# A change to a kernel

A Trainium2 kernel in raw Bass. Each change is traced through the code before it is run; then its result is given, and at the end why.

## The inputs

From the reference program:

~~~python
D_MODEL = 1024
BATCH = 1
SEQ = 1024
DEPTH = 1
DEC_BATCH = 8
DEC_SEQ = 1
PAST_LEN = 8192
PAGE_SIZE = 128
D_MIX = D_MODEL
C_A = D_MIX // 2
C_B = D_MIX - C_A
HEAD_A = 64
H_A = C_A // HEAD_A
LORA_DECAY = 32
LORA_AAA = 32
LORA_GATE = 96
N_SHIFT = 3 * C_A + LORA_DECAY + LORA_AAA + LORA_GATE
N_IN = N_SHIFT + 2 * C_B
SPLIT_A = (C_A, 2 * C_A, 3 * C_A, 3 * C_A + LORA_DECAY, 3 * C_A + LORA_DECAY + LORA_AAA)
CONV_W = 4
LRU_BLOCKS = 8
LRU_BW = C_B // LRU_BLOCKS
LRU_C = 8.0
N_GROUPS = 4
EXP_PER_GROUP = 4
N_EXPERTS = N_GROUPS * EXP_PER_GROUP
TOP_K = 2
D_EXPERT = 256
ALPHA = (2 * DEPTH) ** 0.25
BETA = (8 * DEPTH) ** -0.25
LN_EPS = 1e-5
GN_EPS = 64e-5
kernel_name = "hymba_rwkv7_rglru_hmoe_deepnorm_step"
~~~

The reference program's inputs, by name, type and shape:

~~~text
x_prompt: float32 [1, 1024, 1024]
x_sample: float32 [8, 1, 1024]
c_prompt: float32 [1, 1024]
c_sample: float32 [8, 1024]
state_wkv: float32 [1, 8, 8, 64, 64]
state_shift: float32 [1, 8, 1024]
state_conv: float32 [1, 8, 3, 512]
state_lru: float32 [1, 8, 512]
w_ada: float32 [1, 1024, 6144]
b_ada: float32 [1, 6144]
w_in: float32 [1, 1024, 2720]
mu_shift: float32 [1, 1696]
w0: float32 [1, 512]
w_decay_up: float32 [1, 32, 512]
a0: float32 [1, 512]
w_a_up: float32 [1, 32, 512]
w_g_up: float32 [1, 96, 512]
k_k: float32 [1, 512]
k_a: float32 [1, 512]
r_k: float32 [1, 8, 64]
lnx_gain: float32 [1, 512]
lnx_bias: float32 [1, 512]
conv_w: float32 [1, 4, 512]
conv_b: float32 [1, 512]
w_rgate: float32 [1, 8, 64, 64]
b_rgate: float32 [1, 512]
w_igate: float32 [1, 8, 64, 64]
b_igate: float32 [1, 512]
lru_lambda: float32 [1, 512]
w_out: float32 [1, 1024, 1024]
ln1_gain: float32 [1, 1024]
ln1_bias: float32 [1, 1024]
w_router_group: float32 [1, 1024, 4]
b_router_group: float32 [1, 4]
w_router_expert: float32 [1, 1024, 16]
b_router_expert: float32 [1, 16]
w_exp_gate: float32 [1, 16, 1024, 256]
w_exp_up: float32 [1, 16, 1024, 256]
w_exp_down: float32 [1, 16, 256, 1024]
ln2_gain: float32 [1, 1024]
ln2_bias: float32 [1, 1024]
~~~

## The kernel

This version passes the check below. Parts that the changes do not touch are left out, as marked.

~~~python
from contextlib import ExitStack
import numpy as np
import concourse.bass as bass
from concourse import mybir
ALU = mybir.AluOpType
ACT = mybir.ActivationFunctionType
F32 = mybir.dt.float32
I32 = mybir.dt.int32
U32 = mybir.dt.uint32
AX_X = mybir.AxisListType.X
P = 128
D_MODEL = 1024
# ... lines 13 to 21 left out
GRP = 256
# ... lines 23 to 25 left out
ALPHA = 2 ** 0.25
# ... lines 27 to 29 left out
COLS = [(0, 348), (348, 348), (696, 344)]
# ... lines 31 to 51 left out
def build(nc, x_all, c_t, shift_t, wkv0, conv0, lru0, state_conv, w_ada, b_ada, w_in, w_lo, prm, mu_lo,
# ... lines 53 to 60 left out
    with ExitStack() as ctx:
# ... lines 62 to 65 left out
        ps = ctx.enter_context(nc.psum_tensor("ps", [P, 8, 512], F32))
# ... lines 67 to 84 left out
        before = take(P)
# ... lines 86 to 102 left out
        S = v3(take(2 * HEAD), 2)
# ... lines 104 to 156 left out
        g_ = names("gram_b", "gram_k", "gram_d", "turned", "akv_mm", "u_mm", "w_mm", "z_mm", "rt_mm",
                   "bb_ready", "dt_out", "ak_out", "d_out", "tok_out", "akv_out", "solved",
                   "u_out", "w_out", "z_out", "rh_out", "tt_out", "y_out", "y_mm")
# ... lines 160 to 163 left out
        s_zero = sem("s_zero")
# ... lines 165 to 253 left out
        class Grp:
            def __init__(self, g):
                o = (0, 8448)[g]
                self.c0 = g * GRP
# ... lines 258 to 274 left out
                self.rh = take(256)
                self.u_flat = take(512)
                self.u = self.u_flat.rearrange("p (w a h t) -> p w a h t", w=2, a=2, h=2)
            def bank(self, i):
                return ps[:, self.b + i, :]
        grp = [Grp(0), Grp(1)]
# ... lines 281 to 379 left out
        V, A, T, G = nc.vector, nc.scalar, nc.tensor, nc.gpsimd
        HV = {**h, **g_, **samp}
# ... lines 382 to 649 left out
        def _(pe):
# ... lines 651 to 680 left out
            def project_chunk(n, c, lhs, rows, amid=None):
                c0, w = COLS[c]
# ... lines 683 to 688 left out
                for k in range(KC):
                    if k == KC // 2 and amid:
                        amid(c)
                    mm = T.matmul(ps[0:rows, c, 0:w], lhs(k), hT[:, k, c0:c0 + w],
# ... lines 693 to 712 left out
            for c in range(3):
                c0, w = COLS[c]
                pe.wait_ge(win_out, c + 1)
                for m in range(2):
                    for g in range(4):
                        k = 2 * g + m
                        mm = T.matmul(ps[32 * g:32 * g + 32, c, 0:w], wlo[:, k, 128:160], hT[:, k, c0:c0 + w],
# ... lines 720 to 723 left out
            for c in range(3):
                c0, w = COLS[c]
                pe.wait_ge(win_out, 3 + c + 1)
                T.matmul(ps[0:32, 3 + c, 0:w], fold_lo, pad4[:, PAD + c0:PAD + c0 + w], start=True,
# ... lines 728 to 730 left out
            for j in range(NJ):
# ... lines 732 to 799 left out
                for hf in range(2):
                    it = 2 * j + hf
                    t0 = PAD + hf * HALF
                    AR0, AR1, bb, k2, Bh, Kh, eP, rkp = kept[hf]
                    AR = ARs[hf]
                    def heads():
                        for a in range(2):
                            for hh in range(2):
                                yield hh, a, slice(HEAD * hh, HEAD * hh + HEAD)
                    def stage(g, name, waits, products, last=True):
                        gi = 2 * it + g
                        for w in waits:
                            pe.wait_ge(HV[w], gi + 1)
                        for out, lhs, rhs in products:
                            mm = T.matmul(out, lhs, rhs, start=True, stop=True)
                        if last:
                            mm.then_inc(HV[name], 1)
                    def zunit(g, b):
                        return grp[g].bank(b).rearrange("p (w a h t) -> p w a h t", w=2, a=2, h=2)
                    def toks(g, a):
                        return slice(grp[g].c0 + P * a, grp[g].c0 + P * a + P)
                    def grams(m, n, g, src):
                        q = grp[g]
                        for hh, a, r in heads():
                            mm = T.matmul(q.bank(2 * n + hh)[:, 256 * a:256 * a + 256], src[r, toks(g, a)],
                                          ARs[m][r, :, toks(g, a)], start=True, stop=True)
                        mm.then_inc(HV[("gram_b", "gram_k")[n]], 1)
                    if hf == 0:
                        grams(0, 0, 0, bb)
                        grams(0, 0, 1, bb)
                        grams(0, 1, 0, k2)
                    else:
                        pe.wait_ge(HV["y_roots"], 2 * it)
                        grams(1, 0, 1, bb)
                        pe.wait_ge(HV["half_done"], it)
                    grams(hf, 1, 1, k2)
                    def turn(m, g):
                        q = grp[g]
                        AR0_, Bh_, Kh_ = kept[m][0], kept[m][4], kept[m][5]
                        v0 = PAD + m * HALF + q.c0
                        pe.wait_ge(HV["ak_out"], 4 * j + 2 * m + g + 1)
                        for a in range(2):
                            for b_, o, src in ((2, 0, AR0_[:, toks(g, a)]), (2, 256, Kh_[:, toks(g, a)]),
                                               (3, 0, pv[:, v0 + P * a:v0 + P * a + P]),
                                               (3, 256, Bh_[:, toks(g, a)])):
                                mm = T.transpose(q.bank(b_)[:, o + P * a:o + P * a + P], src, ident)
                        mm.then_inc(HV["turned"], 1)
                    for g in range(hf, 2):
                        turn(hf, g)
                    for g in range(2):
                        q = grp[g]
                        stage(g, "akv_mm", ("tok_out",),
                              [(q.bank(3)[:, P * a + HEAD * hh:P * a + HEAD * hh + HEAD], q.ak[:, hh, a, 0, :],
                                q.vtok[:, a, HEAD * hh:HEAD * hh + HEAD]) for hh, a, r in heads()])
                    pe.wait_ge(p_in, 80 * (j + 1))
                    for g in range(2):
                        q = grp[g]
                        stage(g, "u_mm", ("dt_out", "akv_out"),
                              [(zunit(g, 0)[:, :, a, hh], pinv(hf, g)[:, hh, a], q.z[:, :, a, hh]) for hh, a, r in heads()])
                    for g in range(2):
                        q = grp[g]
                        stage(g, "w_mm", ("u_out",),
                              [(zunit(g, 1)[:, :, a, hh], q.dtg[:, hh, a, 0, :], q.u[:, :, a, hh]) for hh, a, r in heads()])
                    for g in range(2):
                        q = grp[g]
                        stage(g, "z_mm", ("w_out",),
                              [(zunit(g, 2)[:, :, a, hh], pinv(hf, g)[:, hh, a], q.z[:, :, a, hh]) for hh, a, r in heads()])
                    for g in range(2):
                        q = grp[g]
                        stage(g, "rt_mm", ("z_out",),
                              [(q.bank(0)[r, P * a:P * a + P], q.z[:, 0, a, hh, :], q.dtg[:, hh, a, 1, :])
                               for hh, a, r in heads()] +
                              [(q.bank(2 + c)[r, HEAD * a:HEAD * a + HEAD], q.zt[HEAD * c:HEAD * c + HEAD, 0, a, r],
                                q.btok[HEAD * c:HEAD * c + HEAD, a, r]) for hh, a, r in heads() for c in range(2)], False)
                        for a in range(2):
                            for last, left, right in ((False, q.btok, q.zt[:, 1]), (True, q.ktok, q.vtok)):
                                for hh in range(2):
                                    r = slice(HEAD * hh, HEAD * hh + HEAD)
                                    for c in range(2):
                                        t_ = slice(HEAD * c, HEAD * c + HEAD)
                                        mm = T.matmul(q.bank(2 + c)[r, 128 + HEAD * a:128 + HEAD * a + HEAD],
# ... lines 881 to 891 stand in the diff
                    def state_step(g, n):
                        q = grp[g]
# ... lines 894 to 900 stand in the diff
                        if cur:
                            pe.wait_ge(state_out, cur)
                        out = q.bank(0)[:, 256 + HEAD * (n % 2):256 + HEAD * (n % 2) + HEAD]
                        for hh in range(2):
# ... lines 905 to 932 stand in the diff
                    T.matmul(bank[4], blk_mean, Y, start=True, stop=True).then_inc(HV["y_turns"], 1)
                    if hf and j < NJ - 1:
                        keys_chunk(j + 1, 1)
                    pe.wait_ge(HV["y_roots"], 2 * it + 1)
                    for n in range(4):
                        mm = T.matmul(bank[5][:, 2 * n:2 * n + 2], tmp[:, P * n:P * n + P], one_head(blk_mean),
                                      start=True, stop=True)
                    mm.then_inc(HV["y_turns"], 1)
                    if hf == 0:
                        turn(1, 0)
                    if hf and j < NJ - 1:
                        keys_chunk(j + 1, 2)
                    pe.wait_ge(HV["y_sums"], 2 * it + 2)
                    for n in range(4):
                        for hh in range(2):
                            mm = T.matmul(bank[7][HEAD * hh:HEAD * hh + HEAD, P * n:P * n + P],
                                          gnorm[:, 2 * n + hh:2 * n + hh + 1].to_broadcast([P, HEAD]), ident,
                                          start=True, stop=True)
                    mm.then_inc(HV["y_turns"], 1)
            pe.wait_ge(HV["half_done"], 2 * NJ)
            for b_, lhs, rhs in ((4, w_up, pwd), (5, a_up, pad_), (6, g_up, pgd)):
                for j in range(NJ):
                    mm = T.matmul(bank[b_][:, DEC * j:DEC * j + DEC], lhs[:, P * j:P * j + P],
                                  rhs[:, PAD + SEQ:PAD + NTOK], start=True, stop=True)
            mm.then_inc(SAMP["s_up"][0], 1)
            pe.wait_ge(*SAMP["s_sq"])
            T.matmul(bank[3][:, 0:SN], blk_ones, s_t.rearrange("p j b -> p (j b)"), start=True,
                     stop=True).then_inc(SAMP["s_norm"][0], 1)
            for a, w_ in ((0, rg), (1, ig)):
                for j in range(NJ):
                    mm = T.matmul(bank[7][:, SN * a + DEC * j:SN * a + DEC * j + DEC], w_[:, j, :], s_xc[:, j, :],
                                  start=True, stop=True)
            mm.then_inc(SAMP["s_gates"][0], 1)
            def out_half(i, n):
                r0, rt = TILES[ORDER[i]]
                if i >= 2:
                    pe.wait_ge(wo_out, i - 1)
                for k in range(KC):
                    mm = T.matmul(ps[0:rt, 2 * (i % 2) + n, :], yT[:, k, r0:r0 + rt],
                                  wout[:, k, 512 * n:512 * n + 512], start=(k == 0), stop=(k == KC - 1))
                mm.then_inc(wo_mm, 1)
            def out_sample():
                pe.wait_ge(*SAMP["s_done"])
                pe.wait_ge(wo_out, SPOT - 1)
                for n in range(2):
                    for m in range(2):
                        for c in range(NCT):
                            k = 2 * c + m
                            mm = T.matmul(ps[COLT * c:COLT * c + COLT, 2 * (SPOT % 2) + n, :],
                                          arena[:, yT_at + NTOK * k + SEQ:yT_at + NTOK * k + SEQ + COLT],
                                          wout[:, k, 512 * n:512 * n + 512], start=(m == 0), stop=(m == 1))
                mm.then_inc(wo_mm, 1)
            def fold_sample():
                pe.wait_ge(part_out, 1)
                for n in range(2):
                    mm = T.matmul(ps[0:DEC, 2 * (SPOT % 2) + n, :], fold, parts_s[:, 512 * n:512 * n + 512],
                                  start=True, stop=True)
                mm.then_inc(wo_mm, 1)
            def turn_h2(i):
                r0, rt = TILES[ORDER[i]]
                pe.wait_ge(h2_ready, i + 1)
                if i:
                    pe.wait_ge(h2t_out, 2 * i - 1)
                else:
                    pe.wait_ge(*SAMP["s_vrow"])
                    pe.wait_ge(ld_late, 16 * 10)
                for k in range(KC):
                    mm = T.transpose(ps[:, 4 + k // 4, P * (k % 4):P * (k % 4) + rt],
                                     n2[0:rt, i % 2, P * k:P * k + P], ident[0:rt, 0:rt])
                mm.then_inc(h2_turned, 1)
            def route_h2(i):
                t, rt = ORDER[i], TILES[ORDER[i]][1]
                pe.wait_ge(h2t_out, 2 * i + 1)
                for m in range(2):
                    for c in range(NCT):
                        k = 2 * c + m
                        mm = T.matmul(ps[COLT * c:COLT * c + COLT, 6, 2 * P:2 * P + rt], wrt[:, k, :], h2t[:, k, 0:rt],
                                      start=(m == 0), stop=(m == 1))
                mm.then_inc(h2_turned, 1)
            def fold_h2(i):
# ... lines 1013 to 1138 left out
        def _(act):
# ... lines 1140 to 1165 left out
            for c_ in (slice(0, COLS[0][1]), slice(COLS[0][1], SEQ)):
                for k in HT_ACT:
                    last = A.activation(hT[:, k, c_], hT[:, k, c_], ACT.Identity, bias=modT[:, k, 0:1],
                                        scale=modT[:, 8 + k, 0:1])
                last.then_inc(ht_act, 1)
# ... lines 1171 to 1174 left out
            def chunk_out(n, c, dst, gate=None):
                c0, w = COLS[c]
                act.wait_ge(win_mm, 3 * n + c + 1)
                if gate is None:
                    A.activation(dst[:, PAD + c0:PAD + c0 + w], ps[0:dst.shape[0], c, 0:w], ACT.Copy).then_inc(win_out, 1)
                else:
                    if c == 2:
                        A.activation(pgs[:, gate, :], ps[:, c, SEQ - c0:NTOK - c0], ACT.Copy)
                    w = min(w, SEQ - c0)
                    A.activation(yT[:, NJ + gate, c0:c0 + w], ps[:, c, 0:w], ACT.Gelu_apprx_tanh).then_inc(win_out, 1)
# ... lines 1185 to 1195 left out
            for c in range(3):
                c0, w = COLS[c]
                act.wait_ge(ad_mm, c + 1)
                A.activation(pad_[:, PAD + c0:PAD + c0 + w], ps[0:32, 3 + c, 0:w], ACT.Copy).then_inc(ad_out, 1)
# ... lines 1200 to 1203 left out
            for j in range(NJ):
# ... lines 1205 to 1250 left out
                for hf in range(2):
                    it = 2 * j + hf
                    eP = kept[hf][6]
                    def out(g, name, wait, dst, src):
                        act.wait_ge(HV[wait], 2 * it + g + 1)
                        A.activation(dst, src, ACT.Copy).then_inc(HV[name], 1)
                    for g in range(2):
                        q = grp[g]
                        act.wait_ge(HV["turned"], 2 * it + g + 1)
# ... lines 1260 to 1262 left out
                    for g in range(2):
                        q = grp[g]
                        out(g, "akv_out", "akv_mm", q.z_flat[:, 256:512], q.bank(3)[:, 0:256])
                    for g in range(2):
                        out(g, "u_out", "u_mm", grp[g].u_flat, grp[g].bank(0))
                    for g in range(2):
                        out(g, "z_out", "z_mm", grp[g].z_flat, grp[g].bank(2))
                    for g in range(2):
                        q = grp[g]
                        act.wait_ge(HV["y_mm"], 2 * it + g + 1)
                        A.activation(Y[:, q.c0:q.c0 + GRP], q.bank(1)[:, 0:GRP], ACT.Copy).then_inc(HV["y_out"], 1)
# ... lines 1274 to 1276 left out
                    act.wait_ge(HV["y_sums"], 2 * it + 1)
# ... lines 1278 to 1280 left out
                    act.wait_ge(HV["y_turns"], 3 * it + 2)
# ... lines 1282 to 1284 left out
            def tile_act(dst, src, f, scale, bias):
                for j in range(NJ):
                    s_ = dcol(scale, j) if isinstance(scale, int) else scale
                    last = A.activation(dst[:, j, :], src(j), f, scale=s_, bias=dcol(bias, j))
                return last
# ... lines 1290 to 1307 left out
            def h2t_copy(i):
                rt = TILES[ORDER[i]][1]
                act.wait_ge(h2_turned, 2 * i + 1)
                for n in range(2):
                    last = A.activation(h2t[:, 4 * n:4 * n + 4, 0:rt],
                                        ps[:, 4 + n, :].rearrange("p (k t) -> p k t", k=4)[:, :, 0:rt], ACT.Copy)
                last.then_inc(h2t_out, 1)
# ... lines 1315 to 1378 left out
            for t in LAST:
                for a in range(2):
                    last = A.activation(wdiag[t][:, P * a:P * a + P], ident, ACT.Identity, scale=rt_s[5 + a][:, t:t + 1])
                last.then_inc(y_first, 1)
# ... lines 1383 to 1395 left out
        def _(dve):
# ... lines 1397 to 1407 left out
            TT, TS, STT = V.tensor_tensor, V.tensor_scalar, V.scalar_tensor_tensor
# ... lines 1409 to 1449 left out
            for c_ in (slice(0, COLS[0][1]), slice(COLS[0][1], SEQ)):
                for k in HT_DVE:
                    last = TS(hT[:, k, c_], hT[:, k, c_], modT[:, 8 + k, 0:1], modT[:, k, 0:1], ALU.mult, ALU.add)
                if c_.start == 0:
                    last.then_inc(ht_dve, 1)
# ... lines 1455 to 1483 left out
            for j in range(NJ):
                def shift_tile(q, b_, mu, d0=tmp, d1=Y):
# ... lines 1486 to 1489 left out
                    for o, n, before_, d_ in parts:
                        dst = psm[:, q, j, :] if n == DEC else b_[:, o:o + n]
                        last = STT(out=dst, in0=d_, scalar=pcol(mu, j), in1=b_[:, o:o + n], op0=ALU.mult, op1=ALU.add)
                        if n == DEC:
                            return last
                        lag(last)
# ... lines 1496 to 1504 left out
                for n1, cols, sq, lam, cum, eN, aa, kk, AR0, AR1, bb, k2, Bh, Kh, eP, rkp in halves:
                    dve.wait_ge(HV["ta_ready"], n1)
                    lag(TS(lam, lam, -0.5 * DECAY, -0.5 * DECAY, ALU.mult, ALU.add))
                for n1, cols, sq, lam, cum, eN, aa, kk, AR0, AR1, bb, k2, Bh, Kh, eP, rkp in halves:
                    lag(V.tensor_tensor_scan(cum, reset, lam, 0.0, ALU.mult, ALU.add))
                for n1, cols, sq, lam, cum, eN, aa, kk, AR0, AR1, bb, k2, Bh, Kh, eP, rkp in halves:
                    lag(TS(aa, aa, 0.5, 0.5, ALU.mult, ALU.add))
                for n1, cols, sq, lam, cum, eN, aa, kk, AR0, AR1, bb, k2, Bh, Kh, eP, rkp in halves:
# ... lines 1513 to 1516 left out
                for n1, cols, sq, lam, cum, eN, aa, kk, AR0, AR1, bb, k2, Bh, Kh, eP, rkp in halves:
                    lag(TS(sq, aa, pcol(K_A, j), dcol(D_OKA, j), ALU.mult, ALU.add))
                for n1, cols, sq, lam, cum, eN, aa, kk, AR0, AR1, bb, k2, Bh, Kh, eP, rkp in halves:
                    lag(TT(k2, pk[:, cols], sq, ALU.mult))
                dve.wait_ge(HV["k_turns"], 2 * j + 2)
                for n1, cols, sq, lam, cum, eN, aa, kk, AR0, AR1, bb, k2, Bh, Kh, eP, rkp in halves:
                    lag(STT(out=kk, in0=pk[:, cols], scalar=pcol(K_K, j), in1=ps[:, 4 + 2 * ((n1 - 1) % 2), :],
                            op0=ALU.mult, op1=ALU.mult))
                for n1, cols, sq, lam, cum, eN, aa, kk, AR0, AR1, bb, k2, Bh, Kh, eP, rkp in halves:
                    lag(TT(bb, kk, aa, ALU.mult))
                for n1, cols, sq, lam, cum, eN, aa, kk, AR0, AR1, bb, k2, Bh, Kh, eP, rkp in halves:
                    dve.wait_ge(HV["exp_ready"], n1)
                    lag(STT(out=AR0, in0=kk, scalar=-1.0, in1=lam, op0=ALU.mult, op1=ALU.mult))
                for n1, cols, sq, lam, cum, eN, aa, kk, AR0, AR1, bb, k2, Bh, Kh, eP, rkp in halves:
# ... lines 1531 to 1533 left out
                for n1, cols, sq, lam, cum, eN, aa, kk, AR0, AR1, bb, k2, Bh, Kh, eP, rkp in halves:
# ... lines 1535 to 1537 left out
                for n1, cols, sq, lam, cum, eN, aa, kk, AR0, AR1, bb, k2, Bh, Kh, eP, rkp in halves:
                    STT(out=rkp, in0=pr[:, cols], scalar=pcol(R_K, j), in1=k2, op0=ALU.mult,
                        op1=ALU.mult).then_inc(HV["rkp_ready"], 1)
                for n1, cols, sq, lam, cum, eN, aa, kk, AR0, AR1, bb, k2, Bh, Kh, eP, rkp in halves:
                    lag(TT(AR1, pr[:, cols], eP, ALU.mult))
                for n1, cols, sq, lam, cum, eN, aa, kk, AR0, AR1, bb, k2, Bh, Kh, eP, rkp in halves:
                    lag(TT(k2, k2, eN, ALU.mult))
                for n1, cols, sq, lam, cum, eN, aa, kk, AR0, AR1, bb, k2, Bh, Kh, eP, rkp in halves:
# ... lines 1546 to 1551 left out
                    for n in range(2):
                        o = PAD + n * HALF
                        xc = lru_bufs[n][0]
                        lag(STT(out=xc, in0=prec[:, o - 3 + m:o - 3 + m + HALF], scalar=pcol(CW0 + m, j), in1=xc,
                                op0=ALU.mult, op1=ALU.add))
                lag(V.tensor_copy(pxs[:, j, :], prec[:, S0:S1]))
                for n in range(2):
                    o = PAD + n * HALF
                    xc = lru_bufs[n][0]
                    STT(out=xc, in0=prec[:, o:o + HALF], scalar=pcol(CW3, j), in1=xc, op0=ALU.mult,
                        op1=ALU.add).then_inc(HV["conv_ready"], 1)
                dve.wait_ge(HV["solved"], 2 * j + 1)
                m = lanes.rearrange("l (s t) -> l s t", t=32)
                for k in range(1, 31):
                    w = 31 - k
                    prod = lane_tmp[:, 0:k * w].rearrange("l (s t) -> l s t", t=w)
                    link(TT(prod, m[:, 0:k, k:k + 1].to_broadcast([64, k, w]),
                            m[:, k:k + 1, k + 1:32].to_broadcast([64, k, w]), ALU.mult))
                    last = TT(m[:, 0:k, k + 1:32], m[:, 0:k, k + 1:32], prod, ALU.add)
                    if k < 30:
                        link(last)
                last.then_inc(HV["solved"], 1)
                dve.wait_ge(win_out, 6 + 15 * j + 12)
                link(shift_tile(2, pv, MU_V, gbuf[0], gbuf[1]))
                def banks2(g, b_, w):
                    return ps[:, 4 * g + b_:4 * g + b_ + 2, 0:w]
                def strict_b(gi):
                    q = grp[gi % 2]
                    dve.wait_ge(HV["gram_b"], gi + 1)
                    TT(q.dtg.rearrange("p h a w t -> p (h a) (w t)"),
                       banks2(gi % 2, 0, 512).rearrange("p b (a x) -> p (b a) x", a=2),
                       mask_dt.rearrange("p w t -> p (w t)").unsqueeze(1).to_broadcast([P, 4, 256]),
                       ALU.mult).then_inc(HV["dt_out"], 1)
                def strict_k(gi):
                    q = grp[gi % 2]
                    dve.wait_ge(HV["gram_k"], gi + 1)
                    TT(q.ak.rearrange("p h a w t -> p (h a) (w t)"),
                       banks2(gi % 2, 2, 512).rearrange("p b (a x) -> p (b a) x", a=2),
                       mask_ak.rearrange("p w t -> p (w t)").unsqueeze(1).to_broadcast([P, 4, 256]),
                       ALU.mult).then_inc(HV["ak_out"], 1)
                for n in range(2):
                    o = PAD + n * HALF
                    dve.wait_ge(HV["bonus_mm"], 2 * j + n + 1)
                    TT(kept[n][7], ps[:, 3 + 2 * n, :], pv[:, o:o + HALF], ALU.mult).then_inc(HV["bonus_out"], 1)
                for n, (xc, tr, ti, t2, hs) in enumerate(lru_bufs):
                    dve.wait_ge(HV["lru_exp"], 2 * j + n + 1)
                    lag(TT(hs, tr, tr, ALU.mult))
                last_done()
                for xc, tr, ti, t2, hs in lru_bufs:
                    last = STT(out=t2, in0=hs, scalar=1.0, in1=t2, op0=ALU.add, op1=ALU.mult)
                    last.then_inc(HV["q_ready"], 1)
                dve.wait_ge(HV["q_ready"], 2 * j + 2)
                strict_b(4 * j)
                strict_b(4 * j + 1)
                strict_k(4 * j)
                strict_k(4 * j + 1)
                for xc, tr, ti, t2, hs in lru_bufs:
                    lag(TS(ti, ti, 0.5, 0.5, ALU.mult, ALU.add))
                for xc, tr, ti, t2, hs in lru_bufs:
                    lag(TT(ti, ti, xc, ALU.mult))
                for n, (xc, tr, ti, t2, hs) in enumerate(lru_bufs):
                    dve.wait_ge(HV["lru_mult"], 2 * j + n + 1)
                    lag(TT(ti, ti, t2, ALU.mult))
                last_done()
                for n, (xc, tr, ti, t2, hs) in enumerate(lru_bufs):
                    start = lru_bufs[0][2][:, HALF - 1:HALF] if n else 0.0
                    link(V.tensor_tensor_scan(ti, tr, ti, start, ALU.mult, ALU.add))
                V.tensor_copy(lru_last[:, j, 0:1], lru_bufs[1][2][:, HALF - 1:HALF])
                dve.wait_ge(win_out, 6 + 15 * j + 15)
                for n, (xc, tr, ti, t2, hs) in enumerate(lru_bufs):
                    y_ = yT[:, NJ + j, HALF * n:HALF * n + HALF]
                    last = TT(y_, ti, y_, ALU.mult)
                done(last, HV["prep_done"], j + 1)
                for hf in range(2):
                    it = 2 * j + hf
                    n1 = it + 1
                    AR0, AR1, bb, k2, Bh, Kh, eP, rkp = kept[hf]
                    if hf:
                        strict_b(2 * it + 1)
                        strict_k(2 * it + 1)
# ... lines 1632 to 1666 stand in the diff
                        dve.wait_ge(state_out, 8 * (it + 1))
                        lag(V.tensor_copy(sfin[:, j, :], S[:, 0, :]))
                    dve.wait_ge(HV["y_roots"], 2 * it + 2)
                    V.reciprocal(gnorm, gnorm).then_inc(HV["y_sums"], 1)
                    parts = [slice(GRP * g, GRP * g + GRP) for g in range(2)]
                    dve.wait_ge(HV["y_turns"], 3 * it + 3)
                    for c_ in parts:
                        lag(TT(Y[:, c_], Y[:, c_], ps[:, 7, c_], ALU.mult))
                    for c_ in parts:
                        lag(TS(Y[:, c_], Y[:, c_], pcol(LNX_G, j), pcol(LNX_B, j), ALU.mult, ALU.add))
                    for c_ in parts:
                        lag(TT(Y[:, c_], Y[:, c_], rkp[:, c_], ALU.add))
                    last_done()
                    done(TT(yT[:, j, HALF * hf:HALF * hf + HALF], Y, ps[:, 6, :], ALU.mult), HV["half_done"], n1)
            def pb(q):
                return par[:, q, :].unsqueeze(2).to_broadcast([P, NJ, DEC])
            dve.wait_ge(ld_samp, 16 * 6)
            link(TT(s_xc, s_conv[:, :, 0, :], pb(CW0), ALU.mult))
            for m in (1, 2, 3):
                link(TT(s_kk, s_conv[:, :, m, :] if m < 3 else pxs, pb(CW0 + m), ALU.mult))
                link(TT(s_xc, s_xc, s_kk, ALU.add))
            done(TT(s_xc, s_xc, pb(C_BIAS), ALU.add), *SAMP["s_conv"])
            k_, r_, v_ = psm[:, 0], psm[:, 1], psm[:, 2]
            link(TT(s_kk, k_, pb(K_K), ALU.mult))
            done(TT(s_t, s_kk, s_kk, ALU.mult), *SAMP["s_sq"])
            dve.wait_ge(*SAMP["s_wa"])
            link(TS(s_lam, s_lam, -0.5 * DECAY, -0.5 * DECAY, ALU.mult, ALU.add))
            done(TS(s_a, s_a, 0.5, 0.5, ALU.mult, ALU.add), *SAMP["s_lam"])
            dve.wait_ge(*SAMP["s_nrm"])
            link(TS(s_t, s_t, 1e-12, None, ALU.max))
            link(V.reciprocal(s_t, s_t))
            link(TT(s_kk, s_kk, s_t, ALU.mult))
            link(TT(s_t, s_a, pb(K_A), ALU.mult))
            link(TT(s_t, s_t, der[:, D_OKA, :].unsqueeze(2).to_broadcast([P, NJ, DEC]), ALU.add))
            link(TT(s_vecs[:, 2], k_, s_t, ALU.mult))
            link(TT(s_t1, r_, pb(R_K), ALU.mult))
            done(TT(s_t1, s_t1, s_vecs[:, 2], ALU.mult), *SAMP["s_bon"])
            V.tensor_copy(s_vecs[:, 0], r_)
            V.tensor_copy(s_vecs[:, 3], v_)
            TS(s_vecs[:, 4], s_kk, -1.0, None, ALU.mult)
            dve.wait_ge(*SAMP["s_w"])
            TT(s_vecs[:, 5], s_kk, s_a, ALU.mult).then_inc(SAMP["s_vec"][0], 1)
            dve.wait_ge(*SAMP["s_lexp"])
            link(TS(s_ti, s_ti, 0.5, 0.5, ALU.mult, ALU.add))
            link(TT(s_ti, s_ti, s_xc, ALU.mult))
            link(TS(s_gl, s_t2, 1.0, None, ALU.add))
            link(V.reciprocal(s_gl, s_gl))
            done(STT(out=s_t2, in0=s_t2, scalar=2.0, in1=s_gl, op0=ALU.mult, op1=ALU.mult), *SAMP["s_q"])
            dve.wait_ge(*SAMP["s_mult"])
            link(TT(s_ti, s_ti, s_t2, ALU.mult))
            link(TT(s_hs, s_tr, s_lru0, ALU.mult))
            link(TT(s_hs, s_hs, s_ti, ALU.add))
            link(V.tensor_copy(lru_last[:, :, 1:9], s_hs))
            dve.wait_ge(*SAMP["s_gelu"])
            link(TT(yT[:, NJ:2 * NJ, SEQ:NTOK], s_hs, s_mu, ALU.mult))
            dve.wait_ge(*SAMP["s_turn"])
            link(TT(s_bon, ps[:, 5, 0:SN].rearrange("p (j b) -> p j b", j=NJ), v_, ALU.mult))
            link(V.tensor_copy(s_qt[:, 0:512], ps[0:32, 6, :]))
            done(V.tensor_copy(s_qt[:, 512:768], ps[0:32, 7, 0:256]), *SAMP["s_vrow"])
            def krow(n):
                return s_row[:, n, :].unsqueeze(1).to_broadcast([P, 32, HEAD])
            def vrow(x_):
                return x_.unsqueeze(2).to_broadcast([P, 32, HEAD])
            def state_against():
                dve.wait_ge(HV["s_rows"], 16 * 7)
                link(TT(s_T, s_S, krow(3), ALU.mult))
                link(V.tensor_reduce(s_sa, s_T, AX_X, ALU.add))
                link(TT(s_S, s_S, krow(1), ALU.mult))
            def state_removed():
                link(TT(s_T, vrow(s_sa), krow(4), ALU.mult))
                link(TT(s_S, s_S, s_T, ALU.add))
            def state_written():
                link(TT(s_T, vrow(s_vr), krow(2), ALU.mult))
                link(TT(s_S, s_S, s_T, ALU.add))
            def state_read():
                link(TT(s_T, s_S, krow(0), ALU.mult))
                done(V.tensor_reduce(s_yr, s_T, AX_X, ALU.add), *SAMP["s_y"])
            y2 = s_yrow.rearrange("r (h d) -> r h d", h=2)
            sq2 = s_qt[:, 0:P].rearrange("r (h d) -> r h d", h=2)
            def h2b(x_):
# ... lines 1747 to 1768 left out
            for i in range(9):
                t, rt = ORDER[i], TILES[ORDER[i]][1]
                for at_, part in ((1, state_against), (2, state_removed), (3, state_written), (4, state_read),
# ... lines 1772 to 1933 left out
            for i, t in enumerate(LAST):
# ... lines 1935 to 1941 left out
                for c_ in parts:
                    last = STT(out=z_[:, c_], in0=x1[0:rt, t, c_], scalar=ALPHA, in1=z_[:, c_], op0=ALU.mult, op1=ALU.add)
                    if c_ is parts[0]:
                        lag(last)
                last.then_inc(var_ready, 1)
# ... lines 1947 to 2028 left out
~~~

## The check

Each version is built for the chip and then run in the instruction-level simulator with its race detector on. The run must end, and the outputs must be finite and agree with the reference within bounds. A version can fail by a data race, a semaphore race, a deadlock, NaN or inf, wrong values, a read of memory that it has not written, or a refusal by the build. The simulator fills memory that was never written with NaN and refuses most reads of bytes that still belong to an earlier tile.

## Change 1, to the kernel above

~~~diff
--- before.py
+++ after.py
@@ -881,11 +881,13 @@
                                                       left[t_, a, r], right[t_, a, r], start=not last, stop=last,
                                                       skip_group_check=True)
                         mm.then_inc(HV["rt_mm"], 1)
-                    def y_products(g):
+                    def y_solved(g):
                         q = grp[g]
                         for hh, a, r in heads():
                             T.matmul(q.bank(1)[r, P * a:P * a + P], q.z[:, 1, a, hh, :], q.dtg[:, hh, a, 1, :],
                                      start=(a == 0), stop=False, skip_group_check=True)
+                    def y_values(g):
+                        q = grp[g]
                         for hh, a, r in heads():
                             T.matmul(q.bank(1)[r, P * a:P * a + P], q.vtok[:, a, r], q.ak[:, hh, a, 1, :],
                                      start=False, stop=False, skip_group_check=True)
@@ -894,7 +896,6 @@
                         gi = 2 * it + g
                         if n == 0:
                             pe.wait_ge(HV["tt_out"], gi + 1)
-                            pe.wait_ge(HV["rh_out"], gi + 1)
                         cur = 4 * gi + n
                         if cur % 16 == 0:
                             pe.wait_ge(s_zero, j + 1)
@@ -905,28 +906,43 @@
                             r = slice(HEAD * hh, HEAD * hh + HEAD)
                             mm = T.matmul(out[r], q.tt[r, n, :], S[r, n % 2, :], start=True, stop=True)
                         mm.then_inc(state_mm, 1)
+                    def state_read(g, n):
+                        q = grp[g]
+                        if n == 0:
+                            pe.wait_ge(HV["rh_out"], 2 * it + g + 1)
                         for hh in range(2):
                             r = slice(HEAD * hh, HEAD * hh + HEAD)
                             mm = T.matmul(q.bank(1)[r, HEAD * n:HEAD * n + HEAD], S[r, n % 2, :], q.rh[r, HEAD * n:HEAD * n + HEAD],
                                      start=False, stop=(n == 3), skip_group_check=True)
                         if n == 3:
                             mm.then_inc(HV["y_mm"], 1)
-                    y_products(0)
+                    y_solved(0)
                     state_step(0, 0)
-                    y_products(1)
-                    for n in range(1, 4):
-                        state_step(0, n)
+                    y_values(0)
+                    state_read(0, 0)
+                    state_step(0, 1)
+                    y_solved(1)
+                    state_read(0, 1)
+                    state_step(0, 2)
+                    y_values(1)
+                    state_read(0, 2)
+                    state_step(0, 3)
+                    state_read(0, 3)
                     state_step(1, 0)
+                    state_read(1, 0)
                     pe.wait_ge(HV["y_out"], 2 * it + 1)
                     if hf == 0:
                         grams(1, 0, 0, kept[1][2])
                     elif j < NJ - 1:
                         keys_chunk(j + 1, 0)
                     state_step(1, 1)
+                    state_read(1, 1)
                     state_step(1, 2)
+                    state_read(1, 2)
                     if hf == 0:
                         grams(1, 1, 0, kept[1][3])
                     state_step(1, 3)
+                    state_read(1, 3)
                     T.matmul(bank[6], g_up[:, js], pgd[:, t0:t0 + HALF], start=True, stop=True)
                     pe.wait_ge(HV["y_out"], 2 * it + 2)
                     pe.wait_ge(state_out, 8 * (it + 1))
@@ -1632,35 +1648,43 @@
                     for g in range(2):
                         dve.wait_ge(HV["w_mm"], 2 * it + g + 1)
                         TT(grp[g].z_flat, grp[g].z_flat, grp[g].bank(1), ALU.add).then_inc(HV["w_out"], 1)
+                    def reads(g):
+                        q = grp[g]
+                        dve.wait_ge(HV["rt_mm"], 2 * it + g + 1)
+                        TT(q.rh, AR1[:, q.c0:q.c0 + GRP], q.bank(0)[:, 0:GRP], ALU.add).then_inc(HV["rh_out"], 1)
                     def transitions(g):
                         q = grp[g]
-                        gi = 2 * it + g + 1
-                        dve.wait_ge(HV["rt_mm"], gi)
-                        TT(q.rh, AR1[:, q.c0:q.c0 + GRP], q.bank(0)[:, 0:GRP], ALU.add).then_inc(HV["rh_out"], 1)
+                        dve.wait_ge(HV["rt_mm"], 2 * it + g + 1)
                         for n in range(4):
                             end = q.c0 + CHUNK * n + CHUNK - 1
                             last = STT(out=q.tt[:, n, :], in0=ident_h, scalar=eP[:, end:end + 1],
                                        in1=q.bank(2 + n % 2)[:, HEAD * (n // 2):HEAD * (n // 2) + HEAD], op0=ALU.mult, op1=ALU.add)
+                        last.then_inc(HV["tt_out"], 1)
+                    def entering(g):
                         link(V.tensor_copy(into[:, g, :].rearrange("p (a c v) -> p c a v", a=2, c=2),
                                            banks2(g, 2, 256)[:, :, 128:256].rearrange("p c (a v) -> p c a v", a=2)))
-                        last.then_inc(HV["tt_out"], 1)
                     def next_state(g, n):
                         dve.wait_ge(state_mm, 4 * (2 * it + g) + n + 1)
                         TT(S[:, (n + 1) % 2, :], grp[g].bank(0)[:, 256 + HEAD * (n % 2):256 + HEAD * (n % 2) + HEAD],
                            into[:, g, HEAD * n:HEAD * n + HEAD], ALU.add).then_inc(state_out, 1)
                     transitions(0)
+                    entering(0)
+                    reads(0)
                     next_state(0, 0)
+                    reads(1)
+                    next_state(0, 1)
                     transitions(1)
-                    for n in range(1, 4):
-                        next_state(0, n)
+                    next_state(0, 2)
+                    entering(1)
+                    next_state(0, 3)
                     next_state(1, 0)
+                    next_state(1, 1)
                     if hf == 0:
                         strict_b(2 * it + 2)
-                    next_state(1, 1)
                     next_state(1, 2)
+                    next_state(1, 3)
                     if hf == 0:
                         strict_k(2 * it + 2)
-                    next_state(1, 3)
                     dve.wait_ge(HV["y_turns"], 3 * it + 1)
                     TT(Y, Y, ps[:, 4, :], ALU.subtract).then_inc(HV["y_sums"], 1)
                     if hf:
~~~

### Trace

1. Hunks in order.
   - PE: `y_products` is split into `y_solved` (bank 1, z × dtg) and `y_values` (bank 1, vtok × ak).
   - PE `state_step`: `pe.wait_ge(HV["rh_out"], gi + 1)` goes. The step writes bank 0 columns 256..383 from `q.tt` and S.
   - PE: the new `state_read(g, n)` holds the bank 1 products from S and `q.rh`, with the `rh_out` wait at n == 0 and the `y_mm` increment at n == 3.
   - PE order: the steps and reads of group 0 are interleaved with `y_solved(1)` and `y_values(1)`.
   - DVE: `transitions` is split into `reads` (bank 0 columns 0..255 to `q.rh`, `rh_out`), `transitions` (banks 2 and 3 to `q.tt`, `tt_out`) and `entering` (banks 2 and 3 to `into`).
   - DVE order: `reads(0)` comes after `transitions(0)` and `entering(0)`; `reads(1)` comes before `transitions(1)`; `strict_b` and `strict_k` each move one next_state later.

2. Accumulation in bank 1. `y_solved(0)` has `start=(a == 0)`. The heads run a=0 hh=0, a=0 hh=1, a=1 hh=0, a=1 hh=1. Each half of the partitions gets one start. The a=1 columns then find clear bits and overwrite. `y_values` and all reads use start=False. Between them only `state_step` writes, with start=True, and it goes to bank 0. By the Trainium skill's PSUM page a start clears bits only in its own bank and quadrants, so bank 1 keeps its sums. `y_solved(1)` starts in bank 5. The split is sound.

3. Can S be overwritten before it is read? `next_state(0, n+1)` writes `S[:, (n + 2) % 2, :]`, which is the slot that `state_read(0, n)` reads. It waits on `state_mm` from step n+1.
   - n=0: PE issues step(0,0), y_values(0), read(0,0), step(0,1). next_state(0,1) waits for step(0,1), after read(0,0).
   - n=1: read(0,1) is issued before step(0,2).
   - n=2: read(0,2) is issued before step(0,3).
   - Last: read(0,3) comes before step(1,0), and read(1,2) before step(1,3).
   The TensorE page says matmuls complete in program order, so the `state_mm` count covers each read. Closed. In the other direction, read(0,1) needs S slot 1. Step(0,1) waited for `state_out` 1 at it=0, so the slot is written.

4. Counts and deadlock at it=0.
   - DVE raises `tt_out` to 1, runs `entering(0)`, raises `rh_out` to 1, and waits for `state_mm` 1.
   - PE step(0,0) needs `tt_out` 1 and s_zero. Read(0,0) needs `rh_out` 1, which needs only `rt_mm` 1.
   - DVE `reads(1)` needs `rt_mm` 2, issued by PE before any step. Then next_state(0,1) needs `state_mm` 2, from step(0,1).
   - DVE `transitions(1)` raises `tt_out` to 2. Next_state(0,2) and (0,3) need steps that wait only for `state_out` 2 and 3.
   - Step(1,0) needs `tt_out` 2 and `state_out` 4. Read(1,0) needs `rh_out` 2, reached earlier.
   - PE then waits for `y_out` 1, which ACT gives after `y_mm` 1 from read(0,3).
   - `strict_b(2)` needs `gram_b` 3, from `grams(1, 0, 0, ...)` issued before step(1,1). `strict_k(2)` needs `gram_k` 3, issued before step(1,3). No printed PE wait before step(1,3) needs either strict call.
   At hf=1 `keys_chunk(j + 1, 0)` keeps its place; its body is left out. No cycle appears. The totals of `rh_out` and `tt_out` remain one per group.

5. `into`. `entering(0)` is inside `link` and precedes next_state(0,0) on DVE. `entering(1)` precedes next_state(0,3), and next_state(1,0) is the first to read `into[:, 1]`. The definition of `link` is left out, but program order on DVE and the linked copy stand as before. The later write to bank 6, `T.matmul(bank[6], ...)`, is group 1 bank 2. It comes after step(1,0) waited for `state_out` 4, which next_state(0,3) gives after `entering(1)`. Closed.

6. Rewrites of group 0. `grams(1, 0, 0, ...)` writes banks 0 and 1 after `y_out`. `rh_out` was waited in read(0,0), and next_state(0,3) was waited for in step(1,0). `grams(1, 1, 0, ...)` writes banks 2 and 3 long after `entering(0)`, which precedes next_state(0,0). The dtg rewrite by `strict_b` follows `gram_b`, which PE raises after `y_solved(0)`. The ak rewrite by `strict_k` follows `y_values(0)` in the same way. Closed.

7. Who else is in bank 0 while `state_step(0, 0)` writes it? The PE lines are `pe.wait_ge(HV["tt_out"], gi + 1)`, then the write to `q.bank(0)[:, 256 + HEAD * (n % 2):...]`, columns 256..319 on partitions 0..127. The DVE order is:
   - four STTs on banks 2 and 3, the last raising `tt_out`;
   - the copy in `entering(0)`;
   - `TT(q.rh, AR1[...], q.bank(0)[:, 0:GRP], ALU.add)`, reading bank 0 columns 0..255.
   The increment to `tt_out` 1 fires before `reads(0)` is issued. `reads(0)` waits only for `rt_mm` 1, which PE raised before step(0,0). PE waits for `rh_out` 1 only in read(0,0), after the step has been issued.

8. Does any other wait order that pair? For the write to follow the read, PE would need `rh_out` or a later DVE count; at gi=0 it has `tt_out` 1 and s_zero 1, and `if cur:` is false. At gi=2 it adds `state_out` 8, given by next_state(1,3) of the previous half, which is older than this `reads(0)`. For the read to follow the write, DVE would need `state_mm` 1, which is waited only in next_state(0,0), after `reads(0)`. Neither direction is ordered, in any half.

9. Is it harmless because the bytes are disjoint? Bytes 0..1023 are read and 1024..1279 are written, so no value is shared. Both lie in one 2 KiB bank and in all four quadrants. The PSUM page says a TensorE write and a VectorE read of one bank and quadrant at once raise a collision even with disjoint columns, and that the guard must be by bank and quadrant. The copy in `entering(0)` lies between, so the two may miss each other in time, but it is not a guard: PE may be late finishing `y_solved(0)`. The old code had the read before `tt_out` and the `rh_out` wait as well.

10. Group 1 for comparison. `reads(1)` is issued before `transitions(1)`, and next_state(0,1) follows it. Step(1,0) waits for `tt_out` 2 and `state_out` 4, both raised later by the in-order DVE. Bank 4 is safe. Only group 0 is exposed.

11. Weighing. Accumulation, S slots, counts and `into` hold. One fault remains: the step's write to bank 0 of group 0 against the `rh` read of the same bank, ordered by nothing in every half. It changes no bytes, so it would show as a PSUM bank conflict in the race detector and not as wrong values. The remaining doubt is whether the detector flags it when the copy keeps the two apart in time. The forecast is a data race.

Verdict before the run: it fails with a data race (chance of passing: 24 in 100).

### Result

The version failed with a data race.

~~~text
PsumBankConflict: PSUM bank conflict (core 0): DVE READ(ps) and the earlier PE WRITE(ps) both use PSUM bank 0, partitions 0-31, and nothing orders them: the earlier instruction is PE instruction #518 and engine DVE is only synchronized with PE instructions through #485.
Prior Instruction I-7206 :  PE Matmult wait:S[s_zero]>=1 out=[dt.float32@ps_set+256:[[4096, 64], [1, 64]]] in=[dt.float32@arena_set+18418:[[53200, 64], [1, 64]], dt.float32@arena_set+47924:[[53200, 64], [1, 64]]] start_tensor_calc=True stop_tensor_calc=True tile_size=(64, 64) tile_position=(0, 0) 
Current Instruction I-12764 : DVE TensorTensor wait:S[rt_mm]>=1 out=[dt.float32@arena_set+48180:[[53200, 128], [1, 256]]] in=[dt.float32@arena_set+33076:[[53200, 128], [1, 256]], dt.float32@ps_set:[[4096, 128], [1, 256]]] op=AluOpType.add  update:S[rh_out]++1
~~~

## Trying a fix

Steps 7 to 9 found it: PE #518 is state_step(0, 0) writing bank 0 from column 256; the DVE read is reads(0), synchronized only through #485 by `rt_mm` 1. Placing reads(0) after next_state(0, 0) supplies `state_mm`, while `rh_out` still guards step(0, 1).

~~~diff
--- before.py
+++ after.py
@@ -1670,6 +1670,6 @@
                     transitions(0)
                     entering(0)
+                    next_state(0, 0)
                     reads(0)
-                    next_state(0, 0)
                     reads(1)
                     next_state(0, 1)
~~~

The `state_mm` wait of next_state(0, 0) now puts the `rh` read after the first step's write. PE waits for `rh_out` in state_read(0, 0), before it issues step(0, 1), so the next bank 0 write follows the read. No cycle arises, since step(0, 0) needs no `rh_out`, and counts stay the same. The copy to `into` again stands directly before its reader, as in the passing kernel. A second conflict in left-out code is the remaining doubt. Chance of passing: 89 in 100.

The patched version passed the check.

The run confirms that the swap orders the pair and brings up no second fault, though it was not run on a chip. The patch cures the fault: the `rh` read now follows the first step's write and precedes the next. It gives up the place of `reads(0)` ahead of `next_state(0, 0)`, so `q.rh` waits for that step, while the step itself still needs no `rh_out`. The printed lines show no second place to mend.

## Why change 1 failed

By the Trainium skill's PSUM page, accesses by two engines to one bank and quadrant must be ordered, even at disjoint columns. Before the change `q.rh` was computed ahead of the `tt_out` increment, and `state_step` also waited for `rh_out`. That page says an overlap on a chip raises `PSUM_COLLISION` and can corrupt the read, so a run on a chip can be harmed when the timings meet; no chip run shows it.

The trace in hindsight. The forecast was right. Steps 7 and 8 decided it, and both hold. The message settles step 11's doubt: the detector asks for an ordering and does not excuse the pair because a copy stands between.

Step 2 is false in "Between them only `state_step` writes". `y_solved(1)` also writes, in bank 5, as the step itself says, and `y_values(1)` adds to that bank. For group 1, `grams(1, 0, 0, ...)` writes banks 0 and 1 and `grams(1, 1, 0, ...)` banks 2 and 3, between its first product and last read. None is group 1's bank 5, so the conclusion stands on the printed lines.

Steps 4 and 5 lean on the left-out `keys_chunk` and `link`. The patched version passed, so neither hid a fault that the check finds.

To carry over. When a wait is moved from before a matmul to after it, or a PSUM read is moved behind the increment that releases the matmul, check every access by another engine to that bank and quadrant, including disjoint columns, and not only the data the wait was named for.
